# A change to a kernel

A Trainium2 kernel in Tile. Each change is traced through the code before it is run; then its result is given, and at the end why.

## The inputs

From the reference program:

~~~python
D_MODEL = 1024
BATCH = 1
SEQ = 2048
DEPTH = 1
CHUNK = 64
A_LEFT_CHUNKS = 8
A_BAND = (A_LEFT_CHUNKS + 1) * CHUNK
HEAD_DIM = 64
MIX_WIDTH = D_MODEL
A_HEADS = 8
A_WIDTH = A_HEADS * HEAD_DIM
B_HEADS = 4
B_WIDTH = B_HEADS * 2 * HEAD_DIM
A_MAX_REL = 128
A_REL_SIZE = 2 * A_MAX_REL + 1
T5_BUCKETS = 32
T5_MAX_DIST = 128
D_FF = 2816
CONV_WIDTH = 3
Q_BLOCK = 128
RMS_EPS = 1e-6
IN_COLS = 3 * A_WIDTH + 3 * B_WIDTH
kernel_name = "hybrid_chunked_diff_convffn_trunk"
_drawn_inputs = setup_inputs
def setup_inputs(seed: int = 0) -> dict:
    key = jax.random.key(seed)
    ks = jax.random.split(key, 20)
    f32 = jnp.float32
    nrm = lambda k, shape, scale: (jax.random.normal(k, shape, f32) * scale)
    return {
        "x": nrm(ks[0], (BATCH, SEQ, D_MODEL), 1.0),
        "attn_norm_g": 1.0 + nrm(ks[1], (DEPTH, D_MODEL), 0.02),
        "w_in": nrm(ks[2], (DEPTH, D_MODEL, IN_COLS), D_MODEL ** -0.5),
        "a_rel_bias": nrm(ks[3], (DEPTH, A_HEADS, A_REL_SIZE), 0.2),
        "t5_bias": nrm(ks[4], (T5_BUCKETS, 2 * B_HEADS), 0.2),
        "lambda_q1": nrm(ks[5], (DEPTH, HEAD_DIM), 0.1),
        "lambda_k1": nrm(ks[6], (DEPTH, HEAD_DIM), 0.1),
        "lambda_q2": nrm(ks[7], (DEPTH, HEAD_DIM), 0.1),
        "lambda_k2": nrm(ks[8], (DEPTH, HEAD_DIM), 0.1),
        "subln_g": 1.0 + nrm(ks[9], (DEPTH, 2 * HEAD_DIM), 0.02),
        "w_out": nrm(ks[10], (DEPTH, MIX_WIDTH, D_MODEL), MIX_WIDTH ** -0.5),
        "ffn_norm_g": 1.0 + nrm(ks[11], (DEPTH, D_MODEL), 0.02),
        "w_up": nrm(ks[12], (DEPTH, D_MODEL, 2 * D_FF), D_MODEL ** -0.5),
        "conv_w": nrm(ks[13], (DEPTH, CONV_WIDTH, 2 * D_FF), CONV_WIDTH ** -0.5),
        "conv_b": nrm(ks[14], (DEPTH, 2 * D_FF), 0.02),
        "w_down": nrm(ks[15], (DEPTH, D_FF, D_MODEL), D_FF ** -0.5),
        "final_norm_g": 1.0 + nrm(ks[16], (D_MODEL,), 0.02),
    }
def setup_inputs(seed=0):
    import zlib
    import numpy as np
    out = dict(_drawn_inputs(seed))
    spreads = {}
    factors = {'a_rel_bias': 6.279,
     'lambda_q1': 8.0,
     'lambda_k2': 2.745,
     'subln_g': 4.618,
     'ffn_norm_g': 4.076,
     'conv_b': 4.297,
     'final_norm_g': 2.86}
    for name, (base, spread) in spreads.items():
        noise = np.random.default_rng([zlib.crc32(name.encode()), seed]).standard_normal(out[name].shape)
        drawn = base * np.exp(spread * noise) if base else spread * noise
        out[name] = __import__('jax').numpy.asarray(drawn.astype(out[name].dtype))
    for name, factor in factors.items():
        out[name] = (out[name] * factor).astype(out[name].dtype)
    return out
~~~

## The kernel

This version passes the check below. Parts that the changes do not touch are left out, as marked.

~~~python
from contextlib import ExitStack
import concourse.bass as bass
import concourse.tile as tile
from concourse import bass_isa, mybir
from concourse.masks import make_identity
from concourse._compat import with_exitstack
F16 = mybir.dt.float16
F32 = mybir.dt.float32
I32 = mybir.dt.int32
BF16 = mybir.dt.bfloat16
AF = mybir.ActivationFunctionType
ALU = mybir.AluOpType
AX = mybir.AxisListType
PSUM = bass.MemoryType.PSUM
DRAM = bass.MemoryType.DRAM
P = 128
S = 2048
D = 1024
NC = D // P
NT = S // P
TG = 512
NG = S // TG
DFF = 2816
NB = DFF // P
# ... lines 25 to 27 left out
PROF = 383
# ... lines 29 to 38 left out
MB = 3
# ... lines 40 to 55 left out
NK = NB // 2
# ... lines 57 to 77 left out
):
    nc = tc.nc
    V, A = nc.vector, nc.scalar
    const = ctx.enter_context(tc.tile_pool(name="const", bufs=1))
    tiny = ctx.enter_context(tc.tile_pool(name="tiny", bufs=3))
    dram = ctx.enter_context(tc.tile_pool(name="dram", bufs=1, space=DRAM))
    hpool = ctx.enter_context(tc.tile_pool(name="hpool", bufs=4))
    fac = const.tile([P, NC], F32, name="fac")
    nc.gpsimd.memset(fac, 0.0)
# ... lines 87 to 92 stand in the diff
    def rsqrt(dst, ss, n, scale, eps, mul):
        w = tiny.tile([P, 4], F32, name="rs_v", bufs=4)[:, :n]
        y = tiny.tile([P, 4], F32, name="rs_y", bufs=4)[:, :n]
        a = tiny.tile([P, 4], F32, name="rs_a", bufs=4)[:, :n]
        k = 0.5 / (mul * mul)
        V.tensor_scalar(w, ss, scale * k, eps * k, ALU.mult, ALU.add)
        V.tensor_scalar(y.bitcast(I32), w.bitcast(I32), 1, None, ALU.logical_shift_right)
        V.tensor_scalar(y.bitcast(I32), y.bitcast(I32), -1.0, float(0x5F3759DF - 2 ** 22 - 2 ** 31), ALU.mult, ALU.add)
        for it in range(3):
            if n == 1:
                V.scalar_tensor_tensor(a, y, w, y, ALU.mult, ALU.mult)
            else:
                V.tensor_tensor(a, y, y, ALU.mult)
                V.tensor_tensor(a, a, w, ALU.mult)
            V.scalar_tensor_tensor(dst if it == 2 else y, a, 1.5, y, ALU.subtract, ALU.mult)
# ... lines 108 to 130 stand in the diff
        ss = tiny.tile([P, 1], F32, name="ss")
        A.activation(junk, src, AF.Square, accum_out=ss)
# ... lines 133 to 138 stand in the diff
    cb = const.tile([P, 2 * NB], F32, name="cb")
# ... lines 140 to 145 stand in the diff
    nlam = const.tile([P, 1], F32, name="nlam")
    lnk = const.tile([P, 1], F32, name="lnk")
    hT = []
    repf = rep.rearrange("h a b -> h (a b)")
    with ExitStack() as at:
        kv = at.enter_context(tc.tile_pool(name="kv", bufs=8))
        sb = at.enter_context(tc.tile_pool(name="sb", bufs=2))
        wpool = at.enter_context(tc.tile_pool(name="wpool", bufs=1))
        gran = at.enter_context(tc.tile_pool(name="gran", bufs=8))
        ps_mm = at.enter_context(tc.tile_pool(name="ps_mm", bufs=MB, space=PSUM))
# ... lines 156 to 161 stand in the diff
        def granule(name, n=1024, dt=F32):
            shape = [P, n] if dt == F32 else [P, 2, n]
            return gran.tile(shape, dt, name=name, tag="S", bufs=8)
        def to_h(xt, h, t):
            r = tiny.tile([P, 1], F32, name="tn_r")
            hl = granule("hl", D, F16)
# ... lines 168 to 176 left out
        def make_h(tg, xts=None):
            h = hpool.tile([P, 2, NC, TG], F16, name="h")
            hT.append(h)
            for t in range(4):
# ... lines 181 to 187 left out
                if XP(tg, t):
                    nc.gpsimd.tensor_tensor(xs, xt, r.to_broadcast([P, D]), ALU.mult)
                else:
                    A.activation(xs, xt, AF.Copy, scale=r)
                for half in range(2):
                    T = ps_s.tile([P, 4, P], F32, name="T", tag="s")
                    for j in range(4):
                        c = half * 4 + j
                        nc.tensor.transpose(T[:, j], xs[:, c * P:(c + 1) * P], ident)
                    cs = slice(half * 4, half * 4 + 4)
# ... lines 198 to 203 stand in the diff
            nc.scalar.dma_start(cb, conv_b)
            for c in range(4, 8):
                V.tensor_copy(fac[:, c:c + 1], sub)
            lv = sb.tile([P, 4, 64], F32, name="lv", tag="osb", bufs=2)
            nc.scalar.dma_start(lv, lams.rearrange("o (a b) -> o a b", a=4).to_broadcast([P, 4, 64]))
            lj = sb.tile([P, 64], F32, name="lj", tag="osb", bufs=2)
            e = tiny.tile([P, 2], F32, name="e", tag="nb")
            for i in range(2):
                V.tensor_tensor(lj, lv[:, 2 * i], lv[:, 2 * i + 1], ALU.mult)
                V.tensor_reduce(e[:, i:i + 1], lj, AX.X, ALU.add)
            A.activation(e, e, AF.Exp)
            lam = tiny.tile([P, 1], F32, name="lam", tag="sc", bufs=3)
            V.tensor_tensor(lam, e[:, 0:1], e[:, 1:2], ALU.subtract)
            V.tensor_scalar(lam, lam, 0.8 - 0.6, None, ALU.add)
            V.tensor_scalar(nlam, lam, -1.0, None, ALU.mult)
            E = tiny.tile([P, 1], F32, name="lamE", tag="nsc", bufs=3)
            V.tensor_tensor(E, nlam, lam, ALU.max)
# ... lines 221 to 240 stand in the diff
            nc.sync.dma_start(raw, w_in[:, base + 512 * j: base + 512 * j + P].rearrange("(c p) n -> p c n", p=P))
# ... lines 242 to 249 stand in the diff
                A.activation(hl[:, 0], raw, AF.Copy)
                V.tensor_tensor(hl[:, 1], raw, hl[:, 0], ALU.subtract)
            else:
                nc.gpsimd.tensor_tensor(raw, raw, gs.unsqueeze(2).to_broadcast([P, NC, P]), ALU.mult)
                A.activation(hl[:, 0], raw, AF.Copy)
                nc.gpsimd.tensor_tensor(hl[:, 1], raw, hl[:, 0], ALU.subtract)
            w["hl"][j], w["E"][j] = hl, (E, RE)
        def load_bias(w, p):
            (Eq, REq), (Ek, REk), (Ev, _) = (w["E"][j] for j in range(3))
            sc = tiny.tile([P, 1], F32, name="sc", bufs=3)
            V.tensor_scalar(sc, Eq, Ek, 2.0 ** -11, ALU.mult, ALU.mult)
            nsc = tiny.tile([P, 1], F32, name="nsc", bufs=3)
            V.tensor_scalar(nsc, sc, -1.0, None, ALU.mult)
            isc = tiny.tile([P, 1], F32, name="isc", bufs=3)
            V.tensor_scalar(isc, REq, REk, 2.0 ** 11, ALU.mult, ALU.mult)
            w["sc"], w["nsc"] = sc, nsc
            near = kv.tile([P, 2, 256], F32, name="near", bufs=2)
            h0 = 2 * p
            nc.sync.dma_start(
                near, repf[h0:h0 + 2, 127:127 + P * (PROF - 1)]
                .rearrange("h (p m) -> p h m", m=PROF - 1)[:, :, 0:256])
            A.activation(near, near, AF.Copy, scale=isc)
            if p < 4:
                V.tensor_scalar(fac[:, p:p + 1], Ev, 2.0 ** -4, None, ALU.mult)
                far = kv.tile([P, 2, 384], F32, name="far", bufs=1)
                V.tensor_copy(far, near[:, :, 0:1].to_broadcast([P, 2, 384]))
# ... lines 276 to 283 left out
        def project(w, tg, j):
            hl, h = w["hl"][j], hT[tg]
            ps = ps_mm.tile([P, TG], F32, name="mm")
            n = 0
            for c in range(NC):
                for a, b in TERMS:
                    nc.tensor.matmul(ps, lhsT=hl[:, a, c, :], rhs=h[:, b, c, :], start=n == 0, stop=n == 3 * NC - 1)
                    n += 1
            return ps
        def proj_k(w, tg):
            ks = kv.tile([P, 2, TG], F16, name="ks")
# ... lines 295 to 299 left out
        def proj_v(w, tg):
            vs = kv.tile([P, 2, 4, P], F16, name="vs")
            hl, h = w["hl"][2], hT[tg]
            ps = ps_mm.tile([P, 4, P], F32, name="mm")
            for t in range(4):
                n = 0
                for c in range(NC):
                    for a, b in TERMS:
                        nc.tensor.matmul(ps[:, t], lhsT=h[:, a, c, t * P:(t + 1) * P], rhs=hl[:, b, c, :],
                                         start=n == 0, stop=n == 3 * NC - 1)
# ... lines 310 to 397 left out
        def attn_b(p, w, qs, groups, tg):
            osb = sb.tile([P, 4, P], F32, name="osb", bufs=2)
            ssq = tiny.tile([P, 4], F32, name="ssq")
            for t in range(4):
# ... lines 402 to 409 left out
                for f, (a, b) in enumerate(reversed(pieces(0, W, (F,)))):
                    ps = [ps_s.tile([P, 512], F32, name="s") for hd in range(2)]
                    scores([p_[:, :b - a] for p_ in ps], qs, t, groups, a, b)
                    for hd in range(2):
                        if a >= F:
                            bias = w["near"][:, hd, 256 - (W - a):256 - (W - b)]
                        else:
                            bias = w["near"][:, hd, 0:1].to_broadcast([P, b - a])
                        g, a0 = a // 1024, a % 1024
                        V.tensor_tensor_reduce(Sm[hd][g][:, a0:a0 + b - a], ps[hd][:, :b - a], bias, 1.0, m[hd],
                                               ALU.add, ALU.max, mx[:, hd, f:f + 1])
                        m[hd] = mx[:, hd, f:f + 1]
                for hd in range(2):
                    V.tensor_scalar(nb[:, hd:hd + 1], m[hd], w["nsc"], lnk, ALU.mult, ALU.add)
                    for g in range(len(gr)):
                        A.activation(Sm[hd][g], Sm[hd][g], AF.Exp, bias=nb[:, hd:hd + 1], scale=w["sc"],
                                     accum_out=l[:, hd, g:g + 1])
                    if len(gr) == 2:
                        V.tensor_tensor(l[:, hd, 0:1], l[:, hd, 0:1], l[:, hd, 1:2], ALU.add)
                rl = tiny.tile([P, 2], F32, name="rl")
                V.reciprocal(rl, l[:, :, 0])
# ... lines 431 to 433 left out
                for g, (a, b) in enumerate(gr):
                    n = b - a
                    if BP(i, g):
                        A.activation(Sm[1][g], Sm[1][g], AF.Copy, scale=ratio)
                        nc.gpsimd.tensor_tensor(Sm[0][g], Sm[0][g], Sm[1][g], ALU.add)
                    else:
                        V.scalar_tensor_tensor(Sm[0][g], Sm[1][g], ratio, Sm[0][g], ALU.mult, ALU.add)
                    hl = sb.tile([P, 2, n], F16, name="phl", tag="HL", bufs=2)
                    A.activation(hl[:, 0], Sm[0][g], AF.Copy)
                    nc.gpsimd.tensor_tensor(hl[:, 1], Sm[0][g], hl[:, 0], ALU.subtract)
                    pt = sb.tile([P, 2, n // P, P], F16, name="pt", tag="PT", bufs=3)
                    nc.sync.dma_start_transpose(pt.rearrange("p a b q -> p (a b) q"),
                                                hl.rearrange("p a w -> p (a w)"))
                    for j in range(n // P):
                        kt = a // P + j
                        vs = groups[kt // 4][1]
                        for k_, (a_, c_) in enumerate(TERMS):
# ... lines 451 to 453 left out
                A.activation(o, osb[:, t], AF.Square, accum_out=ssq[:, t:t + 1])
                if t == 3:
                    r = tiny.tile([P, 4], F32, name="rb")
                    rsqrt(r, ssq, 4, 1.0 / P, EPS, 2.0 ** 11)
                    V.tensor_tensor(osb, osb, r.unsqueeze(2).to_broadcast([P, 4, P]), ALU.mult)
                    store_oT(p, tg, osb)
                yield
        wam = const.tile([P, NC], F32, name="wam")
        wo, oinv = [], []
        def scan_wo():
# ... lines 464 to 472 stand in the diff
            for c in range(NC):
                if c % 4 == 0:
                    hl = hpool.tile([P, 2, 4, D], F16, name="wohl", tag="h")
                raw = wpool.tile([P, D], F32, name="woraw", tag="wraw", bufs=2)
                nc.sync.dma_start(raw, w_out[c * P:(c + 1) * P, :])
                split(hl[:, 0, c % 4], hl[:, 1, c % 4], raw, gs[:, c:c + 1])
                wo.append(hl[:, :, c % 4])
        def out_proj(pc):
            for t in range(4):
                ss = tiny.tile([P, 2], F32, name="ss2")
                xs = []
                for sd in range(2):
                    i = (2 * pc + sd) * 4 + t
                    oT = wpool.tile([P, 2, NC - 1, P], F16, name="oT", tag="whl", bufs=4)
                    nc.sync.dma_start(oT, oTd[i])
                    lhs = [oT[:, :, c] for c in range(NC - 1)] + [oTl[2 * pc + sd][:, :, t]]
                    xt = kv.tile([P, D], F32, name="x1k", tag="qs", bufs=2) if pc and sd else \
                        wpool.tile([P, D], F32, name="x1", tag="wraw", bufs=2)
                    nc.sync.dma_start(xt, x[i * P:(i + 1) * P, :])
                    ps = [ps_mm.tile([P, TG], F32, name="omm", tag="mm") for n in range(2)]
                    for n in range(2):
                        k = 0
                        for c, oc in enumerate(lhs):
                            for a, b in TERMS:
                                nc.tensor.matmul(ps[n], lhsT=oc[:, a], rhs=wo[ORDER[c]][:, b, n * TG:(n + 1) * TG],
                                                 start=k == 0, stop=k == 3 * NC - 1)
                                k += 1
                        xn = xt[:, n * TG:(n + 1) * TG]
                        V.scalar_tensor_tensor(xn, ps[n], oinv[0], xn, ALU.mult, ALU.add)
                    nc.gpsimd.dma_start(x1d[i], xt)
                    xn = granule("xn")
                    A.activation(xn, xt, AF.Square, accum_out=ss[:, sd:sd + 1])
                    xs.append((xt, xn))
                r = tiny.tile([P, 2], F32, name="r2")
                rsqrt(r, ss, 2, 1.0 / D, EPS, 256.0)
                for sd, (xt, xn) in enumerate(xs):
                    A.activation(xn, xt, AF.Copy, scale=r[:, sd:sd + 1])
                H = slice(0, TG), slice(TG, D)
# ... lines 511 to 516 left out
                for op, n, src, eng in ((0, 2, L, nc.gpsimd), (2, 1, R[:, H[1]], V), (3, 2, T12, V), (5, 2, T34, V)):
                    hl = gran.tile([P, n, 2, TG], F16, name="hl", tag="S", bufs=8)
                    s3 = src.rearrange("p (n d) -> p n d", n=n)
                    A.activation(hl[:, :, 0], s3, AF.Copy)
                    eng.tensor_tensor(hl[:, :, 1], s3, hl[:, :, 0], ALU.subtract)
                    nc.sync.dma_start(
                        td[pc, op:op + n, t * P:(t + 1) * P].rearrange("n t a d -> t n (a d)"),
                        hl.rearrange("p n a d -> p n (a d)"))
                yield
        def weights():
            return {"hl": {}, "E": {}}
# ... lines 528 to 556 left out
        for n, p in enumerate(ORDER):
# ... lines 558 to 569 left out
            first = out_proj(0)
            for tg in range(NG):
# ... lines 572 to 582 left out
                else:
                    for k in LAST[tg - 2]:
                        if k:
                            attend(tiles, k)
                        else:
                            next(first)
# ... lines 589 to 591 left out
    ea = const.tile([P, NB], F32, name="ea")
    pw = const.tile([P, NK], F32, name="pw")
    def down_scale(k1):
        t = tiny.tile([P, NK], F32, name="ds_t", bufs=1)[:, :k1]
        a1 = tiny.tile([P, 1], F32, name="ds_a1", bufs=1)
        a2 = tiny.tile([P, 1], F32, name="ds_a2", bufs=1)
# ... lines 598 to 625 stand in the diff
            for c in range(4):
                for a, b in TERMS:
                    nc.tensor.matmul(ps, lhsT=hl[:, a, wop, c * P:(c + 1) * P], rhs=Tt[:, b, c, :],
                                     start=start and k == 0, stop=k == 11, skip_group_check=not start)
                    k += 1
        def tmp():
            return uy.tile([P, TG], F32, name="tmp", bufs=4)
# ... lines 633 to 639 left out
        def wd_scan(kb, c, raw):
            if c == 0:
                wdm[kb] = tiny.tile([P, 4], F32, name="wd_m", bufs=2)
            V.tensor_reduce(wdm[kb][:, c:c + 1], raw, AX.XYZ, ALU.max, apply_absolute_value=True)
            if c == 3:
                V.tensor_reduce(wdm[kb][:, 0:1], wdm[kb], AX.X, ALU.max)
                pow2_floor(pw[:, kb:kb + 1], wdm[kb][:, 0:1], 2.0 ** -60)
                wds[kb] = tiny.tile([P, 1], F32, name="wd_sc", bufs=2)
                V.reciprocal(wds[kb], pw[:, kb:kb + 1])
                V.tensor_scalar(wds[kb], wds[kb], 2.0 ** 12, None, ALU.mult)
        def hi(dst, src, scale):
            A.activation(dst, src, AF.Copy, scale=scale)
        def lo(dst, src, scale, h):
            V.scalar_tensor_tensor(dst, src, scale, h, ALU.mult, ALU.subtract)
        class Quarter:
            def __init__(self, kb, c):
                self.kb, self.c, self.raw = kb, c, wd_fetch(kb, c)
            def hi1(self):
                self.hl = uy.tile([P, 2, 7, P], F16, name="wdhl", bufs=1)
                hi(self.hl[:, 0, 0], self.raw[:, 0, 0], wds[self.kb])
                hi(self.hl[:, 0, 1:3], self.raw[:, 1], wds[self.kb])
            def lo1(self):
                lo(self.hl[:, 1, 0], self.raw[:, 0, 0], wds[self.kb], self.hl[:, 0, 0])
                lo(self.hl[:, 1, 1:3], self.raw[:, 1], wds[self.kb], self.hl[:, 0, 1:3])
            def sums(self):
                B11, B12, B21, B22 = (self.raw[:, b, h] for b in range(2) for h in range(2))
                nc.gpsimd.tensor_tensor(B11, B12, B11, ALU.subtract)
                nc.gpsimd.tensor_tensor(B12, B22, B12, ALU.subtract)
                nc.gpsimd.tensor_tensor(B22, B22, B11, ALU.subtract)
                nc.gpsimd.tensor_tensor(B21, B21, B22, ALU.subtract)
            def hi2(self):
                hi(self.hl[:, 0, 3:7], self.raw.rearrange("p b h n -> p (b h) n"), wds[self.kb])
            def lo2(self):
                lo(self.hl[:, 1, 3:7], self.raw.rearrange("p b h n -> p (b h) n"), wds[self.kb], self.hl[:, 0, 3:7])
            def store(self):
                nc.sync.dma_start(wdd[self.kb, :, self.c], self.hl)
        class Weights:
            def __init__(self, b):
                self.b = b
                self.gm = tiny.tile([P, 2], F32, name="gm", bufs=4)
                self.edge = [tiny.tile([P, 2], F32, name="edge", bufs=6) for j in range(2)]
            def fetch(self):
                b = self.b
                self.raw = wr_.tile([P, 2, NC, P], F32, name="wuraw", bufs=1)
                for j in range(2):
# ... lines 685 to 705 stand in the diff
                for j in range(2):
# ... lines 707 to 715 stand in the diff
                A11, A12, A21, A22 = A1[:, :TG], A1[:, TG:], A2[:, :TG], A2[:, TG:]
                if n == 0:
                    self.Sx = wr_.tile([P, 4, TG], F32, name="Sx", bufs=1)
                Sx = self.Sx
                a, b, op = ((A21, A22, ALU.add), (Sx[:, 0], A11, ALU.subtract), (A11, A21, ALU.subtract),
                            (A12, Sx[:, 1], ALU.subtract))[n]
                nc.gpsimd.tensor_tensor(Sx[:, n], a, b, op)
# ... lines 723 to 741 stand in the diff
                    self.part(k, False)
                    self.part(k, True)
        Lc, Rc = slice(2, 2 + TG), slice(2 + TG, 2 + D)
        class Piece:
            def __init__(self, b, pc):
                self.b, self.pc, self.u = b, pc, ups[b]
            def halo(self):
                self.U = [uy.tile([P, D + 2], F32, name="U", bufs=4) for j in range(2)]
                for j in range(2):
                    if self.pc == 0:
# ... lines 752 to 754 left out
            def edges(self):
                if self.pc == 0:
                    for j in range(2):
                        nc.gpsimd.tensor_copy(self.u.edge[j], self.U[j][:, D:D + 2])
            def product(self, s):
                hl, pc = self.u.hl, self.pc
                if s in (0, 1, 2, 3, 5):
                    ps = ps_f.tile([P, TG], F32, name="mm")
# ... lines 763 to 765 left out
                wop, top = ((0, 0), (4, 4), (5, 5), (3, 3), (1, 1), (2, 6), (6, 2))[s]
                product(ps, hl, pc, wop, top, start=s not in (4, 6))
            def evict(self, s):
                if s == 0:
                    self.s1 = tmp()
                    A.activation(self.s1, self.m1, AF.Copy)
                elif s == 1:
                    self.u2 = tmp()
                    V.tensor_tensor(self.u2, self.m6, self.s1, ALU.add)
                elif s == 2:
                    self.u3 = tmp()
                    V.tensor_tensor(self.u3, self.m7, self.u2, ALU.add)
                elif s == 3:
                    V.tensor_tensor(self.U[1][:, Rc], self.m5, self.u3, ALU.add)
                elif s == 4:
                    A.activation(self.U[0][:, Lc], self.m1, AF.Copy)
                elif s == 5:
                    V.tensor_tensor(self.U[1][:, Lc], self.m4, self.u3, ALU.add)
                else:
                    V.tensor_tensor(self.U[0][:, Rc], self.m5, self.u2, ALU.add)
            def conv(self, j, tap):
                if tap == 2:
                    Y = uy.tile([P, D], F32, name="Y", bufs=YB)
                    if j:
                        self.val = Y
                    else:
                        self.G = Y
                    cj = j * NB + self.b
                    A.activation(Y, self.U[j][:, 2:], AF.Identity, bias=cb[:, cj:cj + 1],
                                 scale=self.u.taps[j][:, 2:3])
                else:
                    Y = self.val if j else self.G
                    V.scalar_tensor_tensor(Y, self.U[j][:, tap:D + tap], self.u.taps[j][:, tap:tap + 1], Y,
                                           ALU.mult, ALU.add)
            def silu(self):
                A.activation(self.G, self.G, AF.Silu)
            def gate(self):
                V.tensor_tensor(self.G, self.G, self.val, ALU.mult)
# ... lines 804 to 830 stand in the diff
                w = None if n < 2 or n // 2 + 1 >= NB else ups[n // 2 + 1]
                early, late = w if n % 2 == 0 else None, w if n % 2 else None
                x = Piece(b, pc)
                x.product(0)
                if prev:
                    prev.evict(6)
# ... lines 837 to 845 stand in the diff
                x.evict(0)
# ... lines 847 to 907 stand in the diff
            prev.conv(0, 2)
            prev.conv(1, 0)
            prev.conv(0, 1)
            prev.conv(0, 0)
# ... lines 912 to 918 stand in the diff
        gops, xs_, wl, jp = pools[0], pools[1], pools[2:6], pools[6]
        wd, tails, nt = [], [], [0]
        def tail():
            nt[0] += 1
            n = nt[0] - 1
            return tails[n % T0 if n < T1 else (n - T1 + T0) % len(tails)]
        for kb in range(NK):
            if kb < 7:
                pool, tag = (hpool, "h") if kb in (0, 1, 5, 6) else (tpool[{2: 0, 3: 2, 4: 1}[kb]], "t")
                slot = pool.tile([P, 8192], F16, name="wd", tag=tag)
                tails.append(slot[:, 7168:].bitcast(F32))
            else:
                slot = wl[kb - 7].tile([P, 7168], F16, name="wd", tag="w")
            hl = slot[:, :7168].rearrange("p (c a o n) -> p c a o n", c=4, a=2, o=7)
            nc.sync.dma_start(hl, wdd[kb])
            wd.append(hl)
        def load_g(q, kb, scale):
# ... lines 936 to 939 left out
            nc.gpsimd.tensor_tensor(S[:, 0], raw[:, 0], raw[:, 2], ALU.add)
# ... lines 941 to 943 left out
            g = gops.tile([P, 2, 7, P], F16, name="ghl", bufs=5)
            split(g[:, 0, 0:3], g[:, 1, 0:3], raw[:, 1:4], scale[:, kb:kb + 1])
            split(g[:, 0, 3:7], g[:, 1, 3:7], S, scale[:, kb:kb + 1])
            return g
        def down(q, k0, k1, scale):
            ps = [ps_f.tile([P, TG], F32, name="mm") for _ in range(7)]
            ops = ((0, 0), (4, 6), (5, 4), (3, 3), (1, 5), (2, 1), (6, 2))
            last = k1 - (LASTK if q == NT // 2 - 1 else 1)
            g = {}
            order = [(kb, m) for kb in range(k0, last) for m in range(7)]
            order += [(kb, m) for ms in (range(5), range(5, 7)) for kb in range(last, k1) for m in ms]
            for kb, m in order:
                if kb not in g:
                    g[kb] = load_g(q, kb, scale)
                go, wo_ = ops[m]
                for k, (a, c_) in enumerate(TERMS):
                    nc.tensor.matmul(ps[m].rearrange("p (c n) -> p c n", c=4), lhsT=g[kb][:, a, go],
                                     rhs=wd[kb][:, :, c_, wo_],
                                     start=kb == k0 and k == 0, stop=kb == k1 - 1 and k == 2)
            return ps
        def add(xt, ps, iv):
            m1, m6, m7, m5, m4, m2, m3 = ps
            x11, x12, x21, x22 = xt[:, 1, :TG], xt[:, 1, TG:], xt[:, 0, :TG], xt[:, 0, TG:]
            s1, u2, u3 = tail(), tail(), tail()
            A.activation(s1, m1, AF.Copy, scale=iv)
            V.scalar_tensor_tensor(u2, m6, iv, s1, ALU.mult, ALU.add)
            nc.gpsimd.tensor_tensor(x11, x11, s1, ALU.add)
            V.scalar_tensor_tensor(u3, m7, iv, u2, ALU.mult, ALU.add)
            nc.gpsimd.tensor_tensor(x12, x12, u2, ALU.add)
            V.scalar_tensor_tensor(x22, m5, iv, x22, ALU.mult, ALU.add)
            V.scalar_tensor_tensor(x12, m5, iv, x12, ALU.mult, ALU.add)
            nc.gpsimd.tensor_tensor(x21, x21, u3, ALU.add)
            nc.gpsimd.tensor_tensor(x22, x22, u3, ALU.add)
            V.scalar_tensor_tensor(x21, m4, iv, x21, ALU.mult, ALU.add)
            V.scalar_tensor_tensor(x11, m2, iv, x11, ALU.mult, ALU.add)
            V.scalar_tensor_tensor(x12, m3, iv, x12, ALU.mult, ALU.add)
        fg = None
        for q in range(NT // 2):
            first = q == 0
            sc, iv = scales[0 if first else 1]
            ps = down(q, 0, K1S if first else NK, sc)
            xt = xs_.tile([P, 2, D], F32, name="xt", tag="x")
            nc.sync.dma_start(xt, x1d[2 * q:2 * q + 2].rearrange("i p d -> p i d"))
            add(xt, ps, iv)
            if first:
                sc, iv = scales[1]
                add(xt, down(q, K1S, NK, sc), iv)
            if first:
                fg = jp.tile([P, D], F32, name="fg")
                nc.scalar.dma_start(fg, g_fin.to_broadcast([P, D]))
            H = slice(0, TG), slice(TG, D)
            for sd in (0, 1):
                ss = tiny.tile([P, 2], F32, name="ss")
                for h in range(2):
                    y = jp.tile([P, TG], BF16, name="y", bufs=2)
                    A.activation(y, xt[:, sd, H[h]], AF.Square, accum_out=ss[:, h:h + 1])
                V.tensor_tensor(ss[:, 0:1], ss[:, 0:1], ss[:, 1:2], ALU.add)
                r = tiny.tile([P, 1], F32, name="r_f")
                rsqrt(r, ss[:, 0:1], 1, 1.0 / D, EPS, 1.0)
# ... lines 1003 to 1006 left out
                        nc.sync.dma_start(out[i * P:(i + 1) * P, H[h]], xt[:, sd, H[h]])
                if i < NT - 1:
                    nc.sync.dma_start(out[i * P:(i + 1) * P, :], xt[:, sd])
def kernel(**inputs):
# ... lines 1011 to 1017 stand in the diff
        return v.reshape(n, P).T
    lay = {
        "x": a["x"].reshape(S, D),
        "attn_norm_g": cols(a["attn_norm_g"], NC),
        "w_in": a["w_in"][0],
        "rel_rev": a["a_rel_bias"][0][:, ::-1],
        "t5_t": a["t5_bias"].T,
# ... lines 1025 to 1027 left out
        "ffn_norm_g": cols(a["ffn_norm_g"], NC),
        "w_up": a["w_up"][0],
        "conv_w": a["conv_w"][0].reshape(3, 2 * NB, P).transpose(2, 1, 0),
        "conv_b": cols(a["conv_b"], 2 * NB),
        "w_down": a["w_down"][0],
        "final_norm_g": a["final_norm_g"].reshape(1, D),
# ... lines 1034 to 1036 left out
    for name, v in lay.items():
        v = _np.ascontiguousarray(v)
        arrays[f"in_{name}_dram"] = v
        args.append(nc.dram_tensor(f"in_{name}_dram", v.shape, _mybir.dt.from_np(v.dtype), kind="ExternalInput").ap())
    args.append(nc.dram_tensor("out_dram", (S, D), F32, kind="ExternalOutput").ap())
# ... lines 1042 to 1044 left out
    return r.results[0]["out_dram"].reshape(1, S, D)
~~~

## The check

Each version is built for the chip and then run in the instruction-level simulator with its race detector on. The run must end, and the outputs must be finite and agree with the reference within bounds. A version can fail by a data race, a semaphore race, a deadlock, NaN or inf, wrong values, a read of memory that it has not written, or a refusal by the build. The simulator fills memory that was never written with NaN and refuses most reads of bytes that still belong to an earlier tile. Tile gives a tile its slot at its first write; tiles of one tag take their slots in the order in which the code first writes them, while other ready work may be reordered; a deadlock over slots is found when the kernel is built.

## Change 1, to the kernel above

~~~diff
--- before.py
+++ after.py
@@ -87,6 +87,8 @@
     A.activation(fac, fac, AF.Square)
     ident = const.tile([P, P], F32, name="ident")
     make_identity(nc, ident)
+    ones = const.tile([P, P], F32, name="ones")
+    V.memset(ones, 1.0)
     def pow2_floor(dst, src, least):
         V.tensor_scalar(dst, src, least, None, ALU.max)
         V.tensor_scalar(dst.bitcast(I32), dst.bitcast(I32), 0x7F800000, None, ALU.bitwise_and)
@@ -108,23 +110,25 @@
     def split(hi, lo, src, scale):
         A.activation(hi, src, AF.Copy, scale=scale)
         V.scalar_tensor_tensor(lo, src, scale, hi, ALU.mult, ALU.subtract)
-    def weight_scale(raw, f, top, least=2.0 ** -40):
-        C = f.shape[1]
-        if len(raw.shape) > 2:
-            am = tiny.tile([P, 8], F32, name="ws_am")[:, :C]
-            V.tensor_reduce(am, raw, AX.X if len(raw.shape) == 3 else AX.XY, ALU.max, apply_absolute_value=True)
-        else:
-            am = raw
-        V.tensor_tensor(am, am, f, ALU.mult)
-        a1 = tiny.tile([P, 1], F32, name="ws_a1")
-        V.tensor_reduce(a1, am, AX.X, ALU.max, apply_absolute_value=True)
-        a2 = tiny.tile([P, 1], F32, name="ws_a2")
-        nc.gpsimd.partition_all_reduce(a2, a1, P, bass_isa.ReduceOp.max)
+    def root_floor(dst, ss, least):
+        V.tensor_scalar(dst, ss, least, None, ALU.max)
+        V.tensor_scalar(dst.bitcast(I32), dst.bitcast(I32), 1, None, ALU.logical_shift_right)
+        V.tensor_scalar(dst.bitcast(I32), dst.bitcast(I32), float(0x1FC00000), None, ALU.add)
+        V.tensor_scalar(dst.bitcast(I32), dst.bitcast(I32), 0x7F800000, None, ALU.bitwise_and)
+    def row_squares(raw, gmax, junk):
+        ss = tiny.tile([P, 1], F32, name="ws_ss")
+        A.activation(junk, raw, AF.Square, scale=gmax, accum_out=ss)
+        return ss
+    def all_rows(ss, bank):
+        m = bank()
+        nc.tensor.matmul(m[:, :1], lhsT=ones, rhs=ss, start=True, stop=True)
+        return m[:, :1]
+    def scale_of(total, f, top, least):
         E = tiny.tile([P, 1], F32, name="ws_E", bufs=8)
-        pow2_floor(E, a2, least)
+        root_floor(E, total, least)
         RE = tiny.tile([P, 1], F32, name="ws_RE", bufs=8)
         V.reciprocal(RE, E)
-        gs = tiny.tile([P, 8], F32, name="ws_gs")[:, :C]
+        gs = tiny.tile([P, 8], F32, name="ws_gs")[:, :f.shape[1]]
         V.tensor_scalar(gs, f, RE, top, ALU.mult, ALU.mult)
         return E, RE, gs
     def norm_scale(r, src, junk):
@@ -133,6 +137,9 @@
         rsqrt(r, ss, 1, 1.0 / D, EPS, 1024.0)
     ga = const.tile([P, NC], F32, name="ga")
     nc.sync.dma_start(ga, g_attn)
+    gam = const.tile([P, 1], F32, name="gam")
+    V.tensor_reduce(gam, ga, AX.X, ALU.max, apply_absolute_value=True)
+    gfm = const.tile([P, 1], F32, name="gfm")
     gf = const.tile([P, NC], F32, name="gf")
     sub = const.tile([P, 1], F32, name="sub")
     cw = const.tile([P, 2 * NB, 3], F32, name="cw")
@@ -140,6 +147,7 @@
     x1d = dram.tile([NT, P, D], F32, name="x1d")
     oTd = dram.tile([NT, P, 2, NC - 1, P], F16, name="oTd")
     rep = dram.tile([16, P, PROF], F32, name="rep")
+    prof = dram.tile([16, PROF], F32, name="prof")
     td = dram.tile([2, 7, TG, 2, TG], F16, name="td")
     wdd = dram.tile([NK, P, 4, 2, 7, P], F16, name="wdd")
     gd = dram.tile([NB, P, S], F32, name="gd")
@@ -156,6 +164,8 @@
         ps_s = at.enter_context(tc.tile_pool(name="ps_s", bufs=7 - MB, space=PSUM))
         ps_o = at.enter_context(tc.tile_pool(name="ps_o", bufs=1, space=PSUM))
         o_bank, o_n = ps_o.tile([P, 4, P], F32, name="o"), [0]
+        def bank_a():
+            return ps_mm.tile([P, P], F32, name="am", tag="mm")
         def o_tile():
             o_n[0] += 1
             return o_bank[:, o_n[0] % 4]
@@ -198,6 +208,7 @@
                     split(h[:, 0, cs, t * P:(t + 1) * P], h[:, 1, cs, t * P:(t + 1) * P], T, 1.0)
         def make_lambda():
             nc.scalar.dma_start(gf, g_ffn)
+            V.tensor_reduce(gfm, gf, AX.X, ALU.max, apply_absolute_value=True)
             nc.scalar.dma_start(sub, subln)
             V.tensor_scalar(sub, sub, 0.8 * 2.0 ** -11, None, ALU.mult)
             nc.scalar.dma_start(cw, conv_w)
@@ -221,20 +232,24 @@
             V.tensor_scalar(E, E, float(S), 1.0, ALU.mult, ALU.add)
             V.tensor_scalar(E.bitcast(I32), E.bitcast(I32), 23, None, ALU.logical_shift_right)
             V.tensor_scalar(lnk, E.bitcast(I32), -127.0 - 14.0, -LN14 / 14.0, ALU.add, ALU.mult)
+        def replicate(h0, rows):
+            nc.gpsimd.dma_start(prof[h0:h0 + 8], rows)
+            nc.gpsimd.dma_start(rep[h0:h0 + 8].rearrange("h p j -> p h j"),
+                                prof[h0:h0 + 8].unsqueeze(0).to_broadcast([P, 8, PROF]))
         def make_profiles():
             rr = sb.tile([8, 257], F32, name="rr", tag="PT", bufs=3)
             nc.gpsimd.dma_start(rr, rel_rev)
             pa = sb.tile([8, PROF], F32, name="pa", tag="HL", bufs=2)
             V.tensor_copy(pa[:, 0:127], rr[:, 0:1].to_broadcast([8, 127]))
             V.tensor_copy(pa[:, 127:PROF], rr[:, 0:256])
-            nc.gpsimd.dma_start(rep[0:8], pa.unsqueeze(1).to_broadcast([8, P, PROF]))
+            replicate(0, pa)
         def make_profiles_b():
             t5 = sb.tile([8, 32], F32, name="t5", tag="PT", bufs=3)
             nc.gpsimd.dma_start(t5, t5_t)
             pb = sb.tile([8, PROF], F32, name="pb", tag="HL", bufs=2)
             for j0, j1, k in T5_RUNS:
                 V.tensor_copy(pb[:, j0:j1], t5[:, k:k + 1].to_broadcast([8, j1 - j0]))
-            nc.gpsimd.dma_start(rep[8:16], pb.unsqueeze(1).to_broadcast([8, P, PROF]))
+            replicate(8, pb)
         def fetch_w(p, j):
             base = p * P if p < 4 else 1536 + (p - 4) * P
             raw = wpool.tile([P, NC, P], F32, name="wraw", bufs=2)
@@ -242,8 +257,10 @@
             return raw
         def load_w(w, p, j, first=False, raw=None):
             raw = raw or fetch_w(p, j)
-            E, RE, gs = weight_scale(raw, ga, 2.0 ** 13)
             hl = wpool.tile([P, 2, NC, P], F16, name="whl", bufs=4)
+            ss = row_squares(raw, gam, hl.rearrange("p a c n -> p (a c n)").bitcast(F32)
+                             .rearrange("p (c n) -> p c n", c=NC))
+            E, RE, gs = scale_of(all_rows(ss, bank_a), ga, 2.0 ** 13, 2.0 ** -80)
             if first:
                 for c in range(NC):
                     V.tensor_scalar(raw[:, c], raw[:, c], gs[:, c:c + 1], None, ALU.mult)
@@ -464,9 +481,13 @@
             for c in range(NC):
                 raw = wpool.tile([P, D], F32, name="woraw", tag="wraw", bufs=2)
                 nc.sync.dma_start(raw, w_out[c * P:(c + 1) * P, :])
-                V.tensor_reduce(wam[:, c:c + 1], raw, AX.X, ALU.max, apply_absolute_value=True)
+                A.activation(raw, raw, AF.Square, accum_out=wam[:, c:c + 1])
         def load_wo():
-            E, RE, gs = weight_scale(wam, fac, 2.0 ** 13, least=2.0 ** -90)
+            ss = tiny.tile([P, 1], F32, name="ws_ss")
+            V.tensor_tensor(wam, wam, fac, ALU.mult)
+            V.tensor_tensor(wam, wam, fac, ALU.mult)
+            V.tensor_reduce(ss, wam, AX.X, ALU.add)
+            E, RE, gs = scale_of(all_rows(ss, bank_a), fac, 2.0 ** 13, 2.0 ** -120)
             iv = const.tile([P, 1], F32, name="oinv")
             V.tensor_scalar(iv, E, 2.0 ** -13, None, ALU.mult)
             oinv.append(iv)
@@ -598,28 +619,23 @@
         e2 = ea.rearrange("p (k two) -> p k two", two=2)
         V.tensor_tensor(t, e2[:, :k1, 0], e2[:, :k1, 1], ALU.max)
         V.tensor_tensor(t, t, pw[:, :k1], ALU.mult)
-        V.tensor_reduce(a1, t, AX.X, ALU.max)
-        nc.gpsimd.partition_all_reduce(a2, a1, P, bass_isa.ReduceOp.max)
+        V.tensor_tensor(t, t, t, ALU.mult)
+        V.tensor_reduce(a1, t, AX.X, ALU.add)
+        root_floor(a2, all_rows(a1, bank_f), 2.0 ** -120)
         iv = const.tile([P, 1], F32, name=f"dinv{k1}")
-        V.tensor_scalar(iv, a2, 2.0 ** -24, None, ALU.mult)
+        V.tensor_scalar(iv, a2, 2.0 ** -23, None, ALU.mult)
         V.reciprocal(a1, a2)
         sc = const.tile([P, k1], F32, name=f"gsc{k1}")
-        V.tensor_scalar(sc, pw[:, :k1], a1, 2.0 ** 12, ALU.mult, ALU.mult)
+        V.tensor_scalar(sc, pw[:, :k1], a1, 2.0 ** 11, ALU.mult, ALU.mult)
         return sc, iv
     tpool = [ctx.enter_context(tc.tile_pool(name=f"tpool{i}", bufs=1, reuse_waits="tile")) for i in range(3)]
     ps_f = ctx.enter_context(tc.tile_pool(name="ps_f", bufs=8, space=PSUM, reuse_waits="tile"))
+    def bank_f():
+        return ps_f.tile([P, TG], F32, name="am", tag="mm")
     with ExitStack() as fx:
         wr_ = fx.enter_context(tc.tile_pool(name="wr", bufs=1, reuse_waits="tile"))
         wu = [fx.enter_context(tc.tile_pool(name=f"wu{i}", bufs=1, reuse_waits="tile")) for i in range(2)]
         uy = fx.enter_context(tc.tile_pool(name="uy", bufs=1, reuse_waits="tile"))
-        T = {}
-        for k, op in enumerate((0, 4, 5, 3, 1, 6, 2, 7, 11, 12, 10, 8, 13, 9)):
-            if k % 2 == 0:
-                pool, tag = {2: (tpool[0], "t"), 3: (tpool[2], "t"), 4: (tpool[1], "t")}.get(k // 2, (hpool, "h"))
-                slot = pool.tile([P, 2, 2, 4, TG], F16, name="T", tag=tag)
-            nc.sync.dma_start_transpose(slot[:, k % 2].rearrange("p a c t -> p (a c) t"),
-                                        td[op // 7, op % 7].rearrange("t a d -> t (a d)"))
-            T[op] = slot[:, k % 2]
         def product(ps, hl, pc, wop, top, start=True):
             Tt = T[pc * 7 + top]
             k = 0
@@ -685,21 +701,14 @@
                     (nc.scalar if b in WQ else nc.sync).dma_start(
                         self.raw[:, j],
                         w_up[:, j * DFF + b * P: j * DFF + (b + 1) * P].rearrange("(c p) n -> p c n", p=P))
-            def scale1(self):
-                am = tiny.tile([P, 8], F32, name="ws_am")
-                V.tensor_reduce(am, self.raw.rearrange("p j c n -> p c j n"), AX.XY, ALU.max, apply_absolute_value=True)
-                V.tensor_tensor(am, am, gf, ALU.mult)
-                a1 = tiny.tile([P, 1], F32, name="ws_a1")
-                V.tensor_reduce(a1, am, AX.X, ALU.max, apply_absolute_value=True)
-                self.a2 = tiny.tile([P, 1], F32, name="ws_a2")
-                nc.gpsimd.partition_all_reduce(self.a2, a1, P, bass_isa.ReduceOp.max)
-            def scale2(self):
-                E = tiny.tile([P, 1], F32, name="ws_E", bufs=8)
-                pow2_floor(E, self.a2, 2.0 ** -40)
-                RE = tiny.tile([P, 1], F32, name="ws_RE", bufs=8)
-                V.reciprocal(RE, E)
-                self.gs = tiny.tile([P, 8], F32, name="ws_gs")
-                V.tensor_scalar(self.gs, gf, RE, 2.0 ** 12, ALU.mult, ALU.mult)
+            def scan(self):
+                self.hl = wu[self.b % 2].tile([P, 2, 7, TG], F16, name="wuhl")
+                self.ss = row_squares(self.raw, gfm, self.hl.rearrange("p a o d -> p (a o d)").bitcast(F32)[:, :2 * D]
+                                      .rearrange("p (j c n) -> p j c n", j=2, c=NC))
+            def total(self):
+                self.ss = all_rows(self.ss, bank_f)
+            def factors(self):
+                E, RE, self.gs = scale_of(self.ss, gf, 2.0 ** 12, 2.0 ** -80)
                 inv = tiny.tile([P, 1], F32, name="uinv")
                 V.tensor_scalar(inv, E, 2.0 ** -20, None, ALU.mult)
                 self.taps = []
@@ -707,9 +716,9 @@
                     tp = tiny.tile([P, 3], F32, name="taps", bufs=6)
                     V.tensor_scalar(tp, cw[:, j * NB + self.b], inv, None, ALU.mult)
                     self.taps.append(tp)
-            def scaled(self, j):
-                nc.gpsimd.tensor_tensor(self.raw[:, j], self.raw[:, j],
-                                        self.gs.unsqueeze(2).to_broadcast([P, NC, P]), ALU.mult)
+            def scaled(self, c0, c1):
+                for c in range(c0, c1):
+                    A.activation(self.raw[:, :, c], self.raw[:, :, c], AF.Copy, scale=self.gs[:, c:c + 1])
             def sums(self, n):
                 A1 = self.raw[:, 0].rearrange("p c n -> p (c n)")
                 A2 = self.raw[:, 1].rearrange("p c n -> p (c n)")
@@ -723,19 +732,19 @@
                 self.parts = ((0, 2, A1), (2, 1, A22), (3, 4, Sx.rearrange("p n d -> p (n d)")))
             def part(self, k, low):
                 o0, n, src = self.parts[k]
-                if k == 0 and not low:
-                    self.hl = wu[self.b % 2].tile([P, 2, 7, TG], F16, name="wuhl")
                 dst = self.hl[:, :, o0:o0 + n].rearrange("p a n d -> p a (n d)")
                 if low:
                     nc.gpsimd.tensor_tensor(dst[:, 1], src, dst[:, 0], ALU.subtract)
                 else:
                     A.activation(dst[:, 0], src, AF.Copy)
-            def all(self):
+            def first(self):
                 self.fetch()
-                self.scale1()
-                self.scale2()
-                for j in range(2):
-                    self.scaled(j)
+                self.scan()
+                ss = tiny.tile([P, 1], F32, name="ws_a2")
+                nc.gpsimd.partition_all_reduce(ss, self.ss, P, bass_isa.ReduceOp.max)
+                self.ss = ss
+                self.factors()
+                self.scaled(0, NC)
                 for n in range(4):
                     self.sums(n)
                 for k in range(3):
@@ -804,27 +813,37 @@
             def store(self):
                 b, pc = self.b, self.pc
                 nc.sync.dma_start(gd[b, :, pc * D:(pc + 1) * D], self.G)
-            def maxima(self):
-                b, pc, gm = self.b, self.pc, self.u.gm
-                V.tensor_reduce(gm[:, pc:pc + 1], self.G, AX.X, ALU.max, apply_absolute_value=True)
-                if pc == 0:
+            def squares(self):
+                A.activation(self.val, self.G, AF.Square, accum_out=self.u.gm[:, self.pc:self.pc + 1])
+            def bounds(self):
+                b, gm = self.b, self.u.gm
+                if self.pc == 0:
                     return
                 gx = tiny.tile([P, 1], F32, name="gx")
-                V.tensor_reduce(gx, gm, AX.X, ALU.max)
-                pow2_floor(ea[:, b:b + 1], gx, 2.0 ** -60)
+                V.tensor_tensor(gx, gm[:, 0:1], gm[:, 1:2], ALU.add)
+                root_floor(ea[:, b:b + 1], gx, 2.0 ** -120)
                 if b in (2 * K1S - 1, NB - 1):
                     scales.append(down_scale((b + 1) // 2))
         scales = []
         ups = {b: Weights(b) for b in range(2)}
         for b in range(2):
-            ups[b].all()
+            ups[b].first()
         for c in range(4):
             wd_scan(0, c, wd_fetch(0, c))
+        nq = Quarter(0, 0)
+        T = {}
+        for k, op in enumerate((0, 4, 5, 3, 1, 6, 2, 7, 11, 12, 10, 8, 13, 9)):
+            if k % 2 == 0:
+                pool, tag = {2: (tpool[0], "t"), 3: (tpool[2], "t"), 4: (tpool[1], "t")}.get(k // 2, (hpool, "h"))
+                slot = pool.tile([P, 2, 2, 4, TG], F16, name="T", tag=tag)
+            nc.sync.dma_start_transpose(slot[:, k % 2].rearrange("p a c t -> p (a c) t"),
+                                        td[op // 7, op % 7].rearrange("t a d -> t (a d)"))
+            T[op] = slot[:, k % 2]
         ups[2] = Weights(2)
         seq = [(0, 0), (1, 0), (0, 1), (1, 1)] + [(b, pc) for b in range(2, NB) for pc in range(2)]
         ET = mybir.EngineType
         with tc.manual_schedule(engines={ET.PE, ET.DVE, ET.Activation, ET.Pool, ET.SP}):
-            prev, nq = None, Quarter(0, 0)
+            prev = None
             for n, (b, pc) in enumerate(seq):
                 q = nq
                 scan = (n // 4 + 1, n % 4) if n // 4 + 1 < NK else None
@@ -837,9 +856,11 @@
                     prev.edges()
                     prev.conv(1, 1)
                 if early:
-                    early.scale1()
+                    early.scan()
                 if late:
                     late.part(0, False)
+                    late.sums(2)
+                    late.sums(3)
                 x.product(1)
                 raw = wd_fetch(*scan) if scan else None
                 x.halo()
@@ -847,61 +868,62 @@
                 if prev:
                     prev.conv(0, 2)
                     prev.conv(1, 0)
-                q.hi1()
-                q.lo1()
                 if late:
                     late.part(0, True)
                     late.part(1, False)
                 x.product(2)
+                if early:
+                    early.total()
                 x.evict(1)
+                q.hi1()
+                q.lo1()
                 if prev:
                     prev.conv(0, 1)
-                if early:
-                    early.scale2()
-                    early.scaled(0)
-                q.sums()
                 if late:
                     late.part(1, True)
                     late.part(2, False)
                 x.product(3)
                 x.evict(2)
+                q.sums()
+                if early:
+                    early.factors()
                 if prev:
                     prev.conv(0, 0)
-                q.hi2()
-                if early:
-                    early.scaled(1)
                 if late:
                     late.part(2, True)
                 x.product(4)
                 x.evict(3)
                 if prev:
                     prev.silu()
-                q.lo2()
                 if early:
-                    early.sums(0)
-                    early.sums(1)
+                    early.scaled(0, NC // 2)
+                if n % 2 and n // 2 + 2 < NB:
+                    if n >= 3:
+                        ups[n // 2 + 2] = Weights(n // 2 + 2)
+                    ups[n // 2 + 2].fetch()
                 x.product(5)
                 x.evict(4)
+                q.hi2()
                 if prev:
                     prev.gate()
                 if scan:
                     wd_scan(*scan, raw)
-                q.store()
                 if early:
-                    early.sums(2)
-                    early.sums(3)
+                    early.scaled(NC // 2, NC)
                 x.product(6)
                 x.evict(5)
-                x.conv(1, 2)
+                q.lo2()
+                q.store()
                 if prev:
                     prev.store()
-                    prev.maxima()
+                    prev.squares()
+                    prev.bounds()
+                if early:
+                    early.sums(0)
+                    early.sums(1)
+                x.conv(1, 2)
                 if n + 1 < len(seq):
                     nq = Quarter((n + 1) // 4, (n + 1) % 4)
-                if n % 2 and n // 2 + 2 < NB:
-                    if n >= 3:
-                        ups[n // 2 + 2] = Weights(n // 2 + 2)
-                    ups[n // 2 + 2].fetch()
                 prev = x
             prev.evict(6)
             prev.conv(1, 1)
@@ -912,7 +934,8 @@
             prev.silu()
             prev.gate()
             prev.store()
-            prev.maxima()
+            prev.squares()
+            prev.bounds()
     with ExitStack() as dx:
         pools = [dx.enter_context(tc.tile_pool(name=n, bufs=1, reuse_waits="tile"))
                  for n in ("gops", "xs", "wl0", "wl1", "wl2", "wl3", "junk")]
@@ -1011,7 +1034,7 @@
     import numpy as _np
     import concourse.bacc as _bacc
     import concourse.tile as _tile
-    from concourse import mybir as _mybir
+    from concourse import bass_isa, mybir as _mybir
     from concourse.bass_utils import run_bass_kernel_spmd as _run
     a = {k: _np.asarray(v) for k, v in inputs.items()}
     def cols(v, n):
~~~

### Trace

1. Hunks in order.
 - `ones` is a new [128,128] F32 const.
 - `weight_scale` gives way to `root_floor`, `row_squares`, `all_rows` and `scale_of`.
 - `gam` and `gfm` are new [P,1] consts, and `prof` is a new DRAM tile.
 - `bank_a` adds tiles to `ps_mm` tag "mm". `gfm` is filled in `make_lambda`.
 - `replicate` goes through `prof`.
 - `load_w` takes `hl` early and uses it as junk.
 - `scan_wo` and `load_wo` use squares, and `down_scale` uses a matmul total.
 - `bank_f` adds tiles to `ps_f` tag "mm". The loading of `T` moves below the first weights.
 - `Weights.scan/total/factors/scaled` replace `scale1/scale2/scaled`. The allocation of `wuhl` moves from `part(0, False)` to `scan`. `first` replaces `all`.
 - `squares/bounds` replace `maxima`.
 - The scheduled loop is reordered, and the `bass_isa` import moves.

2. Does `root_floor` give a sane power of two? The shift halves the bit pattern, and adding 0x1FC00000 restores the bias. For 1.0, 0x3F800000 >> 1 = 0x1FC00000, and the sum is 0x3F800000. The fp32 ALU rounds integers above 2^24, but near 2^30 that costs only 64 units of mantissa. The mask 0x7F800000 then leaves the exponent. The floor 2^-80 gives 2^-40, the old `least`. E is a power of two close below the root, and both the scale and its inverse use the same E, so values stay consistent.

3. Are the junk views legal? `whl` [P,2,8,128] F16 is 2048 halves, or 1024 F32, viewed as c=8 by n=128, which matches `raw`. `wuhl` [P,2,7,512] is 7168 halves, or 3584 F32; the first 2048 are viewed as 2 by 8 by 128, which matches `self.raw`. Shapes close.

4. Is `all_rows` legal? `lhsT=ones` and `rhs=ss` are SBUF F32, K=128 and N=1, written to column 0 of a PSUM bank with `start=True, stop=True`. `root_floor` then reads that column on VectorE, which may read PSUM. The later users read E from SBUF. `V.memset(ones, 1.0)` writes the operand beforehand. Closed.

5. `first` uses `partition_all_reduce(..., max)` on row sums, where other blocks use a total. Could fp16 overflow? E is at least about half the root of the largest row sum, and that root bounds every scaled entry. So entries are at most about 2^13, and four-term sums at most about 2^15, under 65504. `inv` uses the same E, so the result is consistent.

6. `replicate`: the SBUF rows are written to `prof`, then `prof` is read into `rep`. Two DMAs on one queue are not ordered by the queue, as the Trainium skill's DMA page states. Both accesses name the DRAM tile `prof`, whose write-then-read dependency Tile tracks with a semaphore. `unsqueeze(0).to_broadcast([P, 8, PROF])` matches "h p j -> p h j", [128,8,383].

7. `scan_wo` squares `raw` in place and fills `wam[:, c]`; `load_wo` fetches its own `raw` again. Multiplying by `fac` twice and adding gives the weighted sum of squares. Closed.

8. `fetch` in the loop now sits after `x.product(4)` on odd n. `wuraw` has `bufs=1`. The readers of the earlier raw are `part(0,...)`, `part(1,...)`, `sums(2)` and `sums(3)`, all of them earlier in that trip; `part(2,...)` reads `Sx`. This order is sound.

9. Where does `wuhl` now get its slot? `scan` runs `self.hl = wu[self.b % 2].tile(...)` and writes it at once through `row_squares`. Each `wu[i]` pool has `bufs=1`, so ups[b] needs the slot of ups[b-2]. That slot is free only after every reader of ups[b-2].hl. Who are the readers, trip by trip?
 - `first` puts ups[0].hl in `wu[0]` and ups[1].hl in `wu[1]`.
 - `seq = [(0, 0), (1, 0), (0, 1), (1, 1)] + ...`
 - n=0 and n=1 have w=None, so nothing new is taken.
 - n=2: the piece is (0,1), whose products read `self.u.hl`, that is ups[0].hl in `wu[0]`. Here w = ups[2 // 2 + 1] = ups[2], and n is even, so `early` = ups[2]. `early.scan()` is written before `x.product(1)` and takes `wu[2 % 2]` = `wu[0]`.

 The slot is therefore asked for while products 1 to 6 of the same trip have still to read ups[0].hl.

10. Does anything let that wait end? The first write of ups[2].hl is the ACT Square in `scan`, which waits for the release of ups[0].hl. The release depends on all accessors, the last being the matmuls of `x.product(6)` at n=2. The PE order at n=2 is product(0), product(1), product(2), `early.total()`, product(3), and so on to product(6). `manual_schedule` names ET.PE and ET.Activation, so these streams keep the written order. `early.total()` multiplies `ones` by `self.ss`, the accumulator output of the same Square. The cycle is: Square waits for product(6); product(6) stands behind the total matmul on PE; the total matmul waits for Square. There is a second block on ACT: `x.evict(0)`, which reads m1, stands behind the Square, and product(4) accumulates into m1 after that read.

11. Did the replaced code hold this off? There `scale1` at n=2 wrote no `wuhl`; the tile was taken in `part(0, False)` under `late` at n=3. At n=3 the piece is (1,1), which reads `wu[1]`, so `wu[0]` was already finished with. The move to `scan` drops that separation.

12. Do other trips share the fault? At n=4 the piece is (2,0) on `wu[0]`; early is ups[3] on `wu[1]`, whose old holder ups[1] ended at n=3. At n=6 the piece is (3,0) on `wu[1]`; early is ups[4] on `wu[0]`, whose holder ups[2] ended at n=5. The last early trip, n=40, is (20,0) with ups[21] on `wu[1]`, whose holder ups[19] ended at n=39. Only the interleaved opening, n=2, collides.

13. Remaining places. The extra `ps_f` bank per even trip: a piece takes five banks, m5 lives into the next trip, and the total is one more; about seven live banks fit eight. `squares` writes `self.val` after `gate` has read it, which is ordered by the tile. `bounds` adds two filled columns of `gm`. No fault there.

14. Weighing: the slot cycle at n=2 follows from fixed engine orders and a single-slot pool, so it holds on every schedule and would be met while the kernel is built. No other step yields a failure ahead of it. The forecast is a deadlock over the `wuhl` slot of `wu[0]`.

Verdict before the run: it deadlocks (chance of passing: 4 in 100).

### Result

The version deadlocked.

~~~text
DeadlockException: Deadlock detected!
Tile wuhl_17887 (needed by I-17889, InstActivation from kernel.py::120) is waiting for a slot of tag 'wuhl' (without tag= or offset=, a tile's tag is its name) of pool 'wu0' (bufs=1); all of that tag's slots are held by wuhl_17474.
If the tiles on a line above must be live at the same time, raise bufs= for their tag or give some of them another tag.
  line 1065, in kernel: with _tile.TileContext(nc, schedule_with_timeline_sim=True) as tc:
~~~

## Trying a fix

Steps 9 and 10 found this: I-17889 is the Square in `early.scan()` at n=2, needing wuhl_17887 in pool 'wu0' (bufs=1); wuhl_17474 is `ups[0].hl`. The junk needs another home: `Sx` has exactly 2048 F32 and its previous holder's last reader, `part(2, True)`, comes a trip earlier.

~~~diff
--- before.py
+++ after.py
@@ -703,6 +703,6 @@
                         w_up[:, j * DFF + b * P: j * DFF + (b + 1) * P].rearrange("(c p) n -> p c n", p=P))
             def scan(self):
-                self.hl = wu[self.b % 2].tile([P, 2, 7, TG], F16, name="wuhl")
-                self.ss = row_squares(self.raw, gfm, self.hl.rearrange("p a o d -> p (a o d)").bitcast(F32)[:, :2 * D]
+                self.Sx = wr_.tile([P, 4, TG], F32, name="Sx", bufs=1)
+                self.ss = row_squares(self.raw, gfm, self.Sx.rearrange("p n d -> p (n d)")
                                       .rearrange("p (j c n) -> p j c n", j=2, c=NC))
             def total(self):
@@ -724,6 +724,4 @@
                 A2 = self.raw[:, 1].rearrange("p c n -> p (c n)")
                 A11, A12, A21, A22 = A1[:, :TG], A1[:, TG:], A2[:, :TG], A2[:, TG:]
-                if n == 0:
-                    self.Sx = wr_.tile([P, 4, TG], F32, name="Sx", bufs=1)
                 Sx = self.Sx
                 a, b, op = ((A21, A22, ALU.add), (Sx[:, 0], A11, ALU.subtract), (A11, A21, ALU.subtract),
@@ -733,4 +731,6 @@
             def part(self, k, low):
                 o0, n, src = self.parts[k]
+                if k == 0 and not low:
+                    self.hl = wu[self.b % 2].tile([P, 2, 7, TG], F16, name="wuhl")
                 dst = self.hl[:, :, o0:o0 + n].rearrange("p a n d -> p a (n d)")
                 if low:
~~~

The Square now waits only for the previous block's `part(2, True)`, and `wuhl` is first written at n=3, after product(6) of n=2. Pool sizes stay the same. `sums` overwrites the junk in `Sx` later, in an order Tile tracks. The remaining risk is a second fault the deadlock hid, in the PSUM bank of `total`, the moved `T` loads or the values; the code shows none, so a pass is likely. Chance of passing: 85 in 100.

The patched version passed the check.

The pass confirms for this check that, with `Sx` as junk, the slot cycle is gone; the patched version was not run on a chip. It cures the fault and takes back only the change's move of the `wuhl` allocation into `scan`. "Comes a trip earlier" is false for n=2: ups[1]'s `part(2, True)` runs in `first`, before the loop. Nor does the Square wait "only" for that: `fetch` must land `raw` too. That wuhl_17474 is `ups[0].hl` is inferred, not named.

## Why change 1 failed

The rule that decides the case is that a tile of a one-slot tag can be written first only once every use of the tile in that slot has finished; here the pool's `bufs=1` makes it a one-slot tag. Before the change, `part(0, False)` took the tile under `late` at n=3, when the piece (1,1) reads `wu[1]` and every product that reads `ups[0].hl` stands earlier on PE.

On a chip. The build stops while the instructions are being ordered, so no program exists and nothing reaches a chip.

The trace in hindsight. The forecast was right. Step 9 decided it by finding that `scan` asks for `wu[0]` at n=2, and step 10 closed the cycle through `early.total()`. The trip numbers recount: n=2 is (0,1), n=40 is (20,0) with ups[21]. One false phrase is in step 1, "the `bass_isa` import moves": the diff adds that name to the import inside `kernel`, and the top-level import stays printed. Step 8 is also false where it lists the readers of the earlier raw and puts all of them in that trip: `scan`, `scaled`, `sums(0)` and `sums(1)` read it a trip before, and for the fetch at n=1 every reader runs in `first`; all still come before the fetch, so its conclusion holds. Step 10's "product(4) accumulates into m1" and step 13's bank count rest partly on left-out lines; `evict(4)` reading `self.m1` supports the first. The patched version keeps the new scaling, `replicate`, the totals and the loop order, so its pass bears out for this check that steps 2 to 8 and 13 hide no failure, except for the `wuhl` junk view of step 3, which it replaces with `Sx`. No second fault was named.

To carry over. When a change moves a tile's first write earlier, compare, on every trip, that write's place with the last use of the tile whose slot it needs, and check whether that last use itself waits, through data or an engine's order, on the new write.
